# A change to a kernel

A Trainium2 kernel in raw Bass. Each change is traced through the code before it is run; then its result is given, and at the end why.

## The inputs

From the reference program:

~~~python
D_MODEL = 1024
BATCH = 1
SEQ = 1024
DEPTH = 2
GRID_W = 64
CTX_LEN = 256
CONV_WIDTH = 3
D_CONV = 512
N_DIFF_HEADS = 4
DIFF_QK_DIM = 64
DIFF_V_DIM = 128
D_ATTN = N_DIFF_HEADS * DIFF_V_DIM
N_FOURIER_GROUPS = 8
FOURIER_GROUP = D_MODEL // N_FOURIER_GROUPS
D_FF = 4 * D_MODEL
Q_BLOCK = 128
ROPE_BASE = 10000.0
LN_EPS = 1e-6
SUBLN_EPS = 1e-5
DEEPNORM_ALPHA = (2.0 * DEPTH) ** 0.25
DEEPNORM_BETA = (8.0 * DEPTH) ** -0.25
N_EVEN = (DEPTH + 1) // 2
N_ODD = DEPTH // 2
COL_CONV = 3 * D_CONV
COL_Q = N_DIFF_HEADS * 2 * DIFF_QK_DIM
COL_K = N_DIFF_HEADS * 2 * DIFF_QK_DIM
COL_V = D_ATTN
Q0 = COL_CONV
K0 = Q0 + COL_Q
V0 = K0 + COL_K
D_IN = V0 + COL_V
DEPTH_2 = 1
N_META = 16
D_MIX = D_MODEL
D_POOL = D_MIX // 4
POOL_WINDOWS = (2, 4, 8, 16)
POOL_GROUPS = len(POOL_WINDOWS)
POOL_GW = D_POOL // POOL_GROUPS
D_CONV_2 = D_MIX // 4
CONV_K = 31
D_RNN = D_MIX - D_POOL - D_CONV_2
RG_HEADS = 8
RG_HD = D_RNN // RG_HEADS
RG_CONV_K = 4
RG_C = 8.0
D_FF_2 = 4 * D_MODEL
def setup_inputs(seed=0):
    out = dict(first_inputs(seed))
    for name, value in second_inputs(seed + 1).items():
        if name != "x":
            out[name + "_2"] = value
    return out
def setup_inputs(seed=0):
    import zlib
    import numpy as np
    out = dict(_drawn_inputs(seed))
    spreads = {}
    factors = {'ctx': 4.651,
     'ada_b': 4.2,
     'lambda_qk': 8.0,
     'subln_g': 8.0,
     'convb_dw_b_2': 6.079,
     'convb_ln_g_2': 3.813,
     'convb_ln_b_2': 8.0,
     'rg_b_a_2': 31.682,
     'rg_b_x_2': 8.0,
     'pool_scale_2': 3.05}
    for name, (base, spread) in spreads.items():
        noise = np.random.default_rng([zlib.crc32(name.encode()), seed]).standard_normal(out[name].shape)
        drawn = base * np.exp(spread * noise) if base else spread * noise
        out[name] = __import__('jax').numpy.asarray(drawn.astype(out[name].dtype))
    for name, factor in factors.items():
        out[name] = (out[name] * factor).astype(out[name].dtype)
    return out
~~~

## The kernel

This version passes the check below. Parts that the changes do not touch are left out, as marked.

~~~python
import math
from contextlib import ExitStack
import numpy as np
import concourse.bass as bass
from concourse import mybir
P = 128
F32 = mybir.dt.float32
F32R = mybir.dt.float32r
ALU = mybir.AluOpType
ACT = mybir.ActivationFunctionType
AX_X = mybir.AxisListType.X
T = 1024
D = 1024
TT = T // P
KT = D // P
CH = 512
NCH = T // CH
TPC = CH // P
CTX = 256
# ... lines 20 to 22 left out
BLOCKS = D_FF // (P * FB)
# ... lines 24 to 27 left out
KEYS = T + CTX
# ... lines 29 to 31 left out
META = 16
TM = T + META
# ... lines 34 to 46 left out
def vector_columns():
    start, at, groups = {}, 0, []
    group, used = [], 0
    for name, rows in VECTORS:
        if used + rows > P:
            groups.append(used)
            at, group, used = at + used, [], 0
# ... lines 54 to 60 left out
        self.sem, self.step, self.of = sem, step, of
        self.count, self.value = 0, {}
    def inc(self, *key):
        self.count += self.step
        if key and key in self.value and self.value[key] != self.count:
            raise ValueError(f"{self.sem} {key} is signalled twice or in another order")
        self.value[key] = self.count
        return self.sem, self.step
    def also(self, *key):
        self.value[key] = self.count
    def at(self, *key):
        if key not in self.value and not self.of.counting:
            raise KeyError(f"{self.sem} {key}")
        return self.sem, self.value.get(key, 0)
# ... lines 75 to 79 left out
    def wait_ge(self, sem, value):
        if value > self.seen.get(id(sem), 0):
            self.seen[id(sem)] = value
            self.engine.wait_ge(sem, value)
class Ring:
# ... lines 85 to 89 left out
    def take(self, on, key, *free, slot=None):
        if slot is None:
            slot = self.n % self.size
            self.n = slot + 1
        for signal, of in self.free[slot]:
            on.wait_ge(*signal.at(*of))
        self.free[slot] = free
        self.where[key] = slot
        return slot
    def of(self, *key):
        return self.where.get(key, 0)
# ... lines 101 to 106 left out
    def __init__(self, pieces, after=None, gate=None, zero=False, size=UNIT, ada=None, att=None):
        self.pieces, self.after, self.gate, self.zero = pieces, after, gate, zero
        self.size, self.ada, self.att = size, ada, att
        self.spot, self.before, self.left_by = None, [], ()
class Kernel:
# ... lines 112 to 115 left out
        self.flags, self.freed, self.staged = [], {}, []
# ... lines 117 to 129 left out
    def place(self, name, at, shape, dtype=F32):
        return self.nc.alloc_sbuf_tensor_at(name, shape, dtype, offset=self.base + at)
    def allocate(self):
        self.base = (self.nc.sbuf_base + 31) // 32 * 32
        self.col_at, self.col_groups, n_cols = vector_columns()
        at = 0
# ... lines 136 to 148 left out
        self.small = sb("small", [P, N_SMALL, 16])
# ... lines 150 to 157 left out
        self.temp = [sb(f"temp{i}", [P, CH]) for i in range(5)]
# ... lines 159 to 163 left out
        self.U_lo = sb("U_lo", [P, NCH, KT, CH], F32R)
        self.U_hi = sb("U_hi", [P, NCH, KT, CH], F32R)
# ... lines 166 to 221 left out
        self.dw = [place(f"dw{i}", r_at + 2 * gated + i * 4 * TM, [P, TM]) for i in range(2)]
        xc_at = r_at + 2 * gated + 8 * TM
        self.xc = [place(f"xc{i}", xc_at + i * 4 * TM, [P, TM]) for i in range(4)]
# ... lines 225 to 229 left out
        self.psum = self.stack.enter_context(self.nc.psum_tensor("psum", [P, 8, CH], F32))
# ... lines 231 to 237 left out
        self.banks, self.act_temp, self.stages, self.smalls = Ring(8), Ring(3), Ring(4), Ring(N_SMALL)
# ... lines 239 to 242 left out
        self.gate_turned, self.pe_done, self.ada_taken = s("gate_turned"), s("pe_done"), s("ada_taken")
        self.cc_ok, self.rooted, self.hat_ok = s("cc_ok"), s("rooted"), s("hat_ok")
        self.taken, self.hi = s("taken"), s("hi")
# ... lines 246 to 251 left out
        self.ada_x_ok, self.mod_ok, self.lo, self.gated_ok = s("ada_x_ok"), s("mod_ok"), s("lo"), s("gated_ok")
        self.h_added, self.gate_spread = s("h_added"), s("gate_spread")
        self.dve_done, self.zeroed, self.dve_hat = s("dve_done"), s("zeroed"), s("dve_hat")
# ... lines 255 to 269 left out
    def columns(self, name, i=0, n=1):
        at = self.col_at[name] + i
        return self.cols[:, at:at + n]
    def bank(self, *key):
        return self.psum[:, self.banks.of(*key), :]
# ... lines 275 to 385 left out
        self.first, at = {}, 0
# ... lines 387 to 395 left out
    def place_units(self):
# ... lines 397 to 427 left out
        for u in self.split[:mix]:
            if u.att:
                what, h, i = u.att
                if what == "q":
                    last = [self.att["q", h - 1, i].s] if h else []
                elif h >= 2:
                    last = [self.att["k" if what == "k" else "v", h - 2, i].s]
                elif h == 1:
                    last = [conv + 11]
                else:
                    last = [conv + 8 + i if what == "k" else conv + 10]
# ... lines 439 to 444 left out
        name, blk, what, j = u.spot
# ... lines 446 to 462 left out
        u.before = [("product", (name, blk - 1), "6")] if blk and (what, j) == ("u", 1) else left[hi] + (left[lo] if early else [])
# ... lines 464 to 467 left out
        u.hi, u.lo = (self.page_r[:, page].rearrange("p a n -> p (a n)") for page in (hi, lo))
    def unit(self, name, i=0):
        return self.split[self.first[name] + i]
# ... lines 471 to 490 left out
    on = Waits(sp)
    a, at = k.a, 0
# ... lines 493 to 506 left out
def three_passes(pe, out, l_hi, l_lo, r_hi, r_lo, start, stop, read_between=False):
    pe.matmul(out, l_hi, r_hi, start=start, stop=False, skip_group_check=read_between)
    pe.matmul(out, l_hi, r_lo, start=False, stop=False, skip_group_check=read_between)
    return pe.matmul(out, l_lo, r_hi, start=False, stop=stop, skip_group_check=read_between)
def act_hi(k, act, on, hi, src, *key):
    return act.copy(hi, src).then_inc(*k.hi.inc(*key))
def dve_lo(k, dve, on, lo, src, hi, *key):
    on.wait_ge(*k.hi.at(*key))
    return dve.tensor_tensor(lo, src, hi.bitcast(F32), ALU.subtract).then_inc(*k.lo.inc(*key))
def act_weights(k, act, on, s):
    u, n = k.split[s], k.split[s].size
    if u.gate:
        on.wait_ge(*k.gated_ok.at(s))
    else:
        on.wait_ge(*k.landed(u))
    k.wait_left(on, u.before)
    act_hi(k, act, on, u.hi[:, 0:n], u.raw[:, 0:n], "w", s)
def dve_weights(k, dve, on, s):
    u, n = k.split[s], k.split[s].size
    on.wait_ge(*k.landed(u))
    if u.gate:
        on.wait_ge(*k.gate_ok.at(*u.gate))
        dve.tensor_tensor(u.raw, u.raw, k.row_gate[:], ALU.mult).then_inc(*k.gated_ok.inc(s))
        k.gated_ok.also("gate", *u.gate)
    k.wait_left(on, u.before)
    dve_lo(k, dve, on, u.lo[:, 0:n], u.raw[:, 0:n], u.hi[:, 0:n], "w", s)
    for v in k.beside.get(s, ()):
        dve_ada(k, dve, on, v, (k.row_g, k.row_b)[v.ada[1] % 2][:])
# ... lines 535 to 537 left out
    before = {4: 0, 5: 1, 6: 4, 7: 6}
# ... lines 539 to 570 left out
def dve_mod(k, dve, on, layer, part, conds=1):
# ... lines 572 to 580 left out
def pe_gate_row(k, pe, on, layer, which):
    banks = [k.banks.take(on, ("gate", layer, which, i), (k.gate_ok, (layer, which))) for i in range(2)]
# ... lines 583 to 636 left out
def pe_start(k, pe, on):
# ... lines 638 to 643 left out
    for n, part in enumerate((1, 0)):
        banks = [k.banks.take(on, ("ada row", part, half), (k.ada_row_ok, (part, half))) for half in range(2)]
# ... lines 646 to 682 left out
        scale, bias = scale_bias(k, P, False, "x", t)
# ... lines 684 to 703 left out
    at = 0
# ... lines 705 to 755 left out
def dve_turn_chunk(k, dve, on, stage, c, between=None):
# ... lines 757 to 777 left out
def pe_project(k, pe, on):
# ... lines 779 to 806 left out
        k.freed[u.s] = k.up_done, ("kc", h)
        if h == HEADS - 1:
            pe_ada_sum(k, pe, on, 0, 2, k.row_g)
    V = [k.unit("v", i) for i in range(4)]
# ... lines 811 to 823 left out
        k.freed[u.s] = k.up_done, ("v", TT + CTT - 1)
    for i in range(4):
        for part in range(3):
            m = 3 * i + part
            u = k.unit("conv", m)
            for c in range(NCH):
                freed = (k.dve_done, ("conv", m, c)) if part else (k.taken, ("conv", m, c))
# ... lines 831 to 846 left out
    scale, shift = (lambda i: k.mod[:, 0, 8 + i:9 + i]), (lambda i: k.mod[:, 0, i:i + 1])
# ... lines 848 to 995 left out
def act_att_unit(k, act, on, u):
    what, h, i = u.att
    KK, V = k.KK[h % 2], k.V[h % 2]
    on.wait_ge(*k.landed(u))
    k.wait_left(on, u.before)
    if what == "q":
        if h == 0:
            on.wait_ge(*k.up_done.at("v", TT + CTT - 1))
        last = act.copy(k.Q_hi[:, :, i * CH:(i + 1) * CH], u.raw[:].rearrange("p (c n) -> p c n", c=2))
    elif what == "k":
        last = act.copy(KK[:, i, 0:T], u.raw[:])
    elif what == "x":
        act.copy(KK[:, :, T:KEYS], u.raw[:, 0:2 * CTX].rearrange("p (c n) -> p c n", c=2))
        last = act.copy(V[:, 0, T:KEYS], u.raw[:, 2 * CTX:3 * CTX])
    else:
        last = act.copy(V[:, 0, 0:T], u.raw[:])
    last.then_inc(*k.hi.inc("w", u.s))
def low_att_unit(k, engine, on, u):
    what, h, i = u.att
    KK, V = k.KK[h % 2], k.V[h % 2]
# ... lines 1016 to 1019 left out
    if what == "q":
        s = slice(i * CH, (i + 1) * CH)
        last = engine.tensor_tensor(k.Q_lo[:, :, s], u.raw[:].rearrange("p (c n) -> p c n", c=2),
                                    k.Q_hi[:, :, s].bitcast(F32), ALU.subtract)
    elif what == "k":
        last = engine.tensor_tensor(KK[low, i, 0:T], u.raw[low, :], KK[low, i, 0:T].bitcast(F32), ALU.subtract)
    elif what == "x":
# ... lines 1027 to 1029 left out
        last = engine.tensor_tensor(V[:, 1, T:KEYS], u.raw[:, 2 * CTX:3 * CTX], V[:, 0, T:KEYS].bitcast(F32),
                                    ALU.subtract)
    else:
        last = engine.tensor_tensor(V[:, 1, 0:T], u.raw[:], V[:, 0, 0:T].bitcast(F32), ALU.subtract)
# ... lines 1034 to 1038 left out
    for part, (first, n) in enumerate(SCORE_PARTS):
# ... lines 1040 to 1045 left out
    (first, n), b = T_PARTS[part], T_BANKS[part]
# ... lines 1047 to 1085 left out
    k.banks.n = 0
# ... lines 1087 to 1101 left out
        first, n = T_PARTS[part]
        hi = k.PT_hi[:, first:first + n, :].rearrange("p k n -> p (k n)")
# ... lines 1104 to 1155 left out
        first, n = T_PARTS[part]
        hi, lo = (x[:, first:first + n, :].rearrange("p k n -> p (k n)") for x in (k.PT_hi, k.PT_lo))
# ... lines 1158 to 1223 left out
def pe_down_tile(k, pe, on, stage, tt, units, operands, ready):
    banks = [k.banks.take(on, ("down", stage, tt, half), (k.h_added, (stage, tt, half))) for half in range(2)]
# ... lines 1226 to 1257 left out
    for tt in range(TT):
        if tt in (2, 4):
# ... lines 1260 to 1264 left out
    for tt in range(TT):
# ... lines 1266 to 1284 left out
    for tt in range(TT):
        act_boundary(k, act, on, BOUNDARY[0], tt)
def dve_mix_out(k, dve, on):
# ... lines 1288 to 1290 left out
    dve.tensor_scalar(k.softplus[:, 7, 0:1], k.columns("subln_g"), 1.0 - LAM_INIT, None, ALU.mult).then_inc(
# ... lines 1292 to 1298 left out
    for tt in range(TT):
        if tt in (3, 5):
# ... lines 1301 to 1311 left out
    for tt in range(TT):
        dve_down_tile(k, dve, on, "mix1", tt, 1.0, ready)
        dve_boundary(k, dve, on, BOUNDARY[0], tt)
class Boundary:
    def __init__(self, name, down, rows, rms, scale, shift, from_u, fourier=False):
        self.name, self.down, self.rows, self.rms = name, down, rows, rms
        self.scale, self.shift, self.from_u, self.fourier = scale, shift, from_u, fourier
# ... lines 1319 to 1327 left out
        return self.from_u and tt in ((5,) if self.rows else (5, 7))
# ... lines 1329 to 1334 left out
    def place_free(self, k, on, tt):
        if self.held_back(tt):
            on.wait_ge(*k.down_done.at(self.down, TT - 1, 1))
        elif not self.from_u:
            on.wait_ge(*k.up_done.at(self.down, FB - 1, NCH - 1))
        elif self.name == "post0":
            on.wait_ge(*k.lo.at("u", "heads", 1, HEADS - 1))
        elif self.name == "post2":
            on.wait_ge(*k.pe_done.at("even", KT - 1))
        else:
            on.wait_ge(*k.lo.at("u", "y", NCH - 1, KT - 1))
    def u_free(self, k, on, c):
        if self.from_u:
            on.wait_ge(*k.down_done.at(self.down, TPC - 1 if c == 0 else TT - 1, 1))
        else:
            on.wait_ge(*k.up_done.at(self.down, FB - 1, NCH - 1))
# ... lines 1351 to 1368 left out
def pe_boundary(k, pe, on, b, tt):
    if tt == TT - 2 and not b.fourier:
        pe_turn_chunk(k, pe, on, b.name, 0, [b.place(k, t) for t in range(TPC)], lambda t: on.wait_ge(*b.hat(k, t)))
def pe_boundary_rest(k, pe, on, b):
    pe_turn_chunk(k, pe, on, b.name, 1, [b.place(k, t) for t in range(TPC, TT)], lambda t: on.wait_ge(*b.hat(k, t)))
# ... lines 1374 to 1427 left out
def dve_boundary(k, dve, on, b, tt):
    def gain(t):
        h = k.H[:, t, :]
        mean, scale = k.small[:, k.smalls.of(b.name, "post", t), 12:13], scale_bias(k, P, True, b.name, "post", t)[0]
# ... lines 1432 to 1434 left out
        dve.scalar_tensor_tensor(h, h, mean, k.row_g[:], ALU.subtract, ALU.mult).then_inc(*k.step.inc())
# ... lines 1436 to 1520 left out
QUARTER = {"1": (0, 0), "2": (0, 0), "6": (1, 0), "7": (1, 1), "5": (1, 1), "4": (1, 0), "3": (0, 1)}
# ... lines 1522 to 1547 left out
    at = k.first[name] + 2 * FB * (blk + 1) + j
    return at if at < len(k.split) else None
def pe_mlp(k, pe, on, name, before, after):
    for blk in range(BLOCKS):
# ... lines 1552 to 1566 left out
        for tt in range(TT):
            pe_down_tile(k, pe, on, stage, tt, downs, lambda j, tt: a_operands(k, j, tt),
                         lambda j, tt: on.wait_ge(*k.lo.at("a", stage, j, tt // TPC)))
# ... lines 1570 to 1582 left out
    at = k.banks.n
# ... lines 1584 to 1595 left out
    k.banks.n = (at + TPC) % 8
# ... lines 1597 to 1607 left out
    hi, src = (weight_part(k, p, 0), weight_sum(k, p)) if weights else (act_part(k, p, 0), act_sum(k, p))
# ... lines 1609 to 1628 left out
    for what in behind_tile(blk, q):
        if what in ("1", "2"):
# ... lines 1631 to 1638 left out
    for what in behind_tile(blk, q):
        if what in ("1", "2"):
# ... lines 1641 to 1653 left out
    at = ADA_LANDS[e]
# ... lines 1655 to 1668 left out
def act_mlp(k, act, on, name, before, after):
    for blk in range(BLOCKS):
        stage = (name, blk)
        last = blk == BLOCKS - 1
        for q, (i, c) in enumerate(up_order(blk)):
# ... lines 1674 to 1678 left out
            act.activation(k.temp[t][:], k.bank("up", stage, i, c), ACT.Relu).then_inc(*k.relu_done.inc(stage, i, c))
            square = k.act_page[:, FB + i if last else i, c]
            on.wait_ge(*k.relu_done.at(stage, i, c))
            act.activation(square, k.temp[t][:], ACT.Square).then_inc(*k.squared.inc(stage, i, c))
# ... lines 1683 to 1701 left out
        for tt in range(TT):
# ... lines 1703 to 1708 left out
def dve_fold(k, dve, on, stage, j):
# ... lines 1710 to 1715 left out
    dve.tensor_tensor(a[:, j, 1], a[:, j, 0], a[:, j, 1], ALU.subtract).then_inc(*k.folded.inc(stage, "7", j))
    on.wait_ge(*k.folded.now())
    dve.tensor_tensor(a[:, j, 0], total, a[:, j, 0], ALU.subtract).then_inc(*k.folded.inc(stage, "6", j))
    on.wait_ge(*k.folded.now())
    dve.tensor_tensor(a[:, j + 2, 0], a[:, j + 2, 0], a[:, j, 0], ALU.subtract).then_inc(*k.folded.inc(stage, "3", j))
# ... lines 1721 to 1723 left out
def dve_quarter_tile(k, dve, on, stage, p, t, alpha, ready):
    rows, cols = QUARTER[p]
    tt = rows * TPC + t
# ... lines 1727 to 1740 left out
def dve_mlp(k, dve, on, name, before, alpha, after):
    for blk in range(BLOCKS):
        stage = (name, blk)
        last = blk == BLOCKS - 1
# ... lines 1745 to 1765 left out
        if not last:
            if blk:
                ready = lambda tt: on.wait_ge(*k.h_added.at((name, blk - 1), "3", TPC - 1))
# ... lines 1769 to 1783 left out
        ready = lambda tt: on.wait_ge(*k.h_added.at((name, blk - 1), "3", TPC - 1))
        if name == "mlp0":
            dve_gate_row(k, dve, on, 1, 0)
        for tt in range(TT):
# ... lines 1788 to 1794 left out
def pool_products(k, pool, on, name, gate):
    for blk in range(BLOCKS - 1):
# ... lines 1797 to 1809 left out
        pool.tensor_tensor(b11, b12, b11, ALU.subtract).then_inc(*k.pool_folded.inc(stage, "5"))
        on.wait_ge(*k.pool_folded.now())
        pool.tensor_tensor(n, b22, b11, ALU.subtract).then_inc(*k.pool_folded.inc(stage, "6"))
        on.wait_ge(*k.pool_folded.now())
        pool.tensor_tensor(b12, b22, b12, ALU.subtract).then_inc(*k.pool_folded.inc(stage, "7"))
        on.wait_ge(*k.lo.at("weight", stage, "2"))
        on.wait_ge(*k.pool_folded.now())
        pool.tensor_tensor(b21, b21, n, ALU.subtract).then_inc(*k.pool_folded.inc(stage, "4"))
        on.wait_ge(*k.pool_folded.now())
        for p in ("7", "5", "4", "3"):
            on.wait_ge(*k.hi.at("weight", stage, p))
            pool.tensor_tensor(weight_part(k, p, 1), weight_sum(k, p), weight_part(k, p, 0).bitcast(F32),
                               ALU.subtract).then_inc(*k.pool_lo.inc("weight", stage, p))
# ... lines 1823 to 1832 left out
def act_odd_fold(k, act, on, t):
    on.wait_ge(*k.dve_done.at("odd fold", t))
    on.wait_ge(*k.up_done.at(("mlp0", BLOCKS - 1), FB - 1, NCH - 1))
    act_hi(k, act, on, odd_fold(k, 0, t), groups(k.fold_temp[t % 2][:]), "fold", t)
def dve_odd_fold(k, dve, on, t):
    b = BOUNDARY[1]
    if t == 0:
        on.wait_ge(*k.lo.at("a", ("mlp0", BLOCKS - 1), FB - 1, NCH - 1))
# ... lines 1841 to 1845 left out
    temp = k.fold_temp[t % 2]
    dve.tensor_tensor(temp[:], k.XF[:, t, :], k.XF[:, t + ODD_TILES, :], ALU.subtract).then_inc(
# ... lines 1848 to 1853 left out
def pool_folds(k, pool, on):
# ... lines 1855 to 1859 left out
    pool.tensor_tensor(x[4], x[0], x[2], ALU.subtract).then_inc(*k.pool_done.inc("even fold", 1, 0))
    pool.tensor_tensor(x[5], x[0], x[2], ALU.add).then_inc(*k.pool_done.inc("even fold", 0, 0))
    for which, src in ((1, x[4]), (0, x[5])):
        on.wait_ge(*k.hi.at("even fold", which, 0))
        on.wait_ge(*k.pool_done.at("even fold", which, 0))
        pool.tensor_tensor(even_fold(k, 1, 2 * which), groups(src), even_fold(k, 0, 2 * which).bitcast(F32),
                           ALU.subtract).then_inc(*k.pool_done.inc("even low", which))
def pe_fourier(k, pe, on):
    tables = [k.unit("table", i) for i in range(4)]
    banks = []
    for t in range(ODD_TILES):
# ... lines 1871 to 1873 left out
        at = t % 2 * CH
        for g in range(KT):
# ... lines 1876 to 1879 left out
            if t == ODD_TILES - 1:
                m.then_inc(*k.pe_done.inc("odd", g))
    for u in tables[0:2]:
        k.freed[u.s] = k.pe_done, ("odd", KT - 1)
    def evens(g):
# ... lines 1885 to 1895 left out
        m.then_inc(*k.pe_done.inc("even", g))
    def channels(g):
# ... lines 1898 to 1901 left out
        for half in range(2):
# ... lines 1903 to 1912 left out
            if half:
                m.then_inc(*k.pe_done.inc("y1", g))
# ... lines 1915 to 1919 left out
    k.freed[tables[2].s] = k.pe_done, ("even", KT - 1)
    k.freed[tables[3].s] = k.pe_done, ("y1", KT - 1)
# ... lines 1922 to 1925 left out
        for tt in range(TT):
# ... lines 1927 to 1946 left out
def act_fourier(k, act, on):
# ... lines 1948 to 1952 left out
    def odds(g):
        on.wait_ge(*k.pe_done.at("odd", g))
# ... lines 1955 to 1959 left out
    def evens(g):
        on.wait_ge(*k.pe_done.at("even", g))
        if g >= 2:
            on.wait_ge(*k.pe_done.at("y1", g - 2))
        for n, (src, dst) in enumerate(even_parts(k, 0, g)):
            act.activation(dst, src, ACT.Copy, scale=k.mod[:, 1, 8 + g:9 + g]).then_inc(*k.hi.inc("even", g, n))
    def channels(g):
        on.wait_ge(*k.pe_done.at("y1", g))
# ... lines 1968 to 1972 left out
    at = k.first["fout"]
# ... lines 1974 to 1987 left out
    for tt in range(TT):
        act_boundary(k, act, on, BOUNDARY[2], tt)
def dve_fourier(k, dve, on):
# ... lines 1991 to 1993 left out
    dve.tensor_tensor(x[6], x[1], x[3], ALU.subtract).then_inc(*k.dve_done.inc("even fold", 1, 1))
# ... lines 1995 to 2005 left out
    def odds(g):
        on.wait_ge(*k.hi.at("odd", g))
        dve.scalar_tensor_tensor(k.odd_lo[:, g], k.bank("odd", g).rearrange("p (a n) -> p a n", a=2),
                                 k.mod[:, 1, 8 + g:9 + g], k.odd_hi[:, g].bitcast(F32), ALU.mult,
                                 ALU.subtract).then_inc(*k.lo.inc("odd", g))
    def evens(g):
        scale = k.mod[:, 1, 8 + g:9 + g]
        on.wait_ge(*k.hi.at("even", g, 1))
        ends, first = k.bank("even", g)[:, 256::P], k.first_sum[:, g, :]
# ... lines 2015 to 2021 left out
        dve.tensor_tensor(e_lo[:, 0, ::2 * P], first, e_hi[:, 0, ::2 * P].bitcast(F32), ALU.subtract).then_inc(
# ... lines 2023 to 2030 left out
    at = k.first["fout"]
# ... lines 2032 to 2047 left out
        for tt in range(TT):
# ... lines 2049 to 2078 left out
IN2 = 14
POOLED = 8
GELU = 10
def in2_parts(m):
    return (0, 1, -1) if m < GELU else (0, 1)
IN2_ORDER = [(m, 0) for m in range(4)] + [(m, c) for m in range(4) for c in (1, -1)] + \
    [(m, c) for m in range(4, IN2) for c in in2_parts(m)]
# ... lines 2086 to 2095 stand in the diff
    return TAP_ORDER[first:first + TAPS_BEHIND.get(m, 0)]
def columns_of(buf, off, c):
    return buf[:, off:off + META] if c < 0 else buf[:, off + META + c * CH:off + META + (c + 1) * CH]
def in2_done(k, m, c):
    return k.up_done.at("meta", m) if c < 0 else k.up_done.at("post3", ("in2", m), c)
def in2_bank(k, m, c):
    return k.bank("meta", m)[:, 0:META] if c < 0 else k.bank("up", "post3", ("in2", m), c)
def y_part(k, j, c):
    if c < 0:
        return k.U_meta_hi[:, j, :], k.U_meta_lo[:, j, :]
    return k.U_hi[:, c, j, :], k.U_lo[:, c, j, :]
def rg_work(k, j):
    if j % 2 == 0:
        return k.gated[0][:, 0:TM], k.gated[1][:, 0:TM], k.cx[:, 0:TM]
    return k.work[:], k.dw[0][:], k.dw[1][:]
def rg_work_free(k, on, j):
    if j >= 2:
        on.wait_ge(*k.lo.at("u", "y", NCH - 1, 4 + j - 2))
    else:
        on.wait_ge(*k.lo.at("pooled", 1, NCH - 1))
        on.wait_ge(*k.lo.at("z", NCH - 1, 1))
def dw_temp(k, pair):
    return k.temp[3 + pair] if pair < 2 else k.temp[k.act_temp.of("dw", pair)]
def pooled_of(k, i):
    return (k.cx[:, 0:TM], k.work[:])[i]
def u_free_of_in2(k, on, c):
    on.wait_ge(*k.up_done.at("post3", ("in2", IN2 - 1), c))
def pe_turn_taps(k, pe, on):
    on.wait_ge(*k.dve_done.at("tap", CONV_K - 1, 0))
    on.wait_ge(*k.dve_done.at("tap", CONV_K - 1, 1))
    for pair in range(TPC):
        n = k.banks.take(on, ("dw", pair), (k.taken, ("dw", pair)))
        for i in range(2):
            for j in range(2):
                s = slice((2 * pair + i) * P, (2 * pair + i + 1) * P)
                last = pe.transpose(k.psum[:, n, (2 * i + j) * P:(2 * i + j + 1) * P], k.dw[j][:, s], k.ident[:])
        last.then_inc(*k.pe_done.inc("dw", pair))
def pe_turn_back(k, pe, on):
    for pair in range(TPC):
# ... lines 2135 to 2137 left out
        on.wait_ge(*k.taken.at("dw", pair))
        v = dw_temp(k, pair)
        for i in range(2):
            for j in range(2):
                at = (2 * (pair % 2) + i) * P
                last = pe.transpose(k.psum[:, back[j], at:at + P], v[:, (2 * i + j) * P:(2 * i + j + 1) * P], k.ident[:])
        last.then_inc(*k.pe_done.inc("back", pair))
def pe_mixers(k, pe, on):
    b = BOUNDARY[3]
    for m, c in IN2_ORDER:
        if (m, c) == (3, 0):
            pe_boundary_rest(k, pe, on, b)
        if (m, c) == (0, 1):
            on.wait_ge(*k.hat_ok.at("meta"))
            n = k.banks.take(on, ("meta",), (k.dve_done, ("meta",)))
            for j in range(KT):
                last = pe.transpose(k.psum[:, n, j * META:(j + 1) * META], k.meta_hat[:, j * P:(j + 1) * P],
                                    k.ident[0:META, 0:META])
            last.then_inc(*k.turned.inc("meta"))
# ... lines 2157 to 2160 left out
        u = k.unit("in2", m)
        freed = (k.dve_done if m in (2, 3) else k.taken), ("in2", m, c)
        if c >= 0:
            pe_up(k, pe, on, "post3", u, ("in2", m), c, freed)
            continue
        W_hi, W_lo = (x.rearrange("p (k m) -> p k m", k=KT) for x in (u.hi, u.lo))
        on.wait_ge(*k.lo.at("um"))
        n = k.banks.take(on, ("meta", m), freed)
        for j in range(KT):
            last = three_passes(pe, k.psum[:, n, 0:META], W_hi[:, j, :], W_lo[:, j, :], k.U_meta_hi[:, j, :],
                                k.U_meta_lo[:, j, :], j == 0, j == KT - 1)
        last.then_inc(*k.up_done.inc("meta", m))
# ... lines 2173 to 2196 stand in the diff
    for which in range(2):
        for c, at, size in RG_PARTS:
            hi, lo = y_part(k, 4 + j, c)
            on.wait_ge(*k.lo.at("xc", j, c))
            n = k.banks.take(on, ("gates", j, which, c), (k.taken, ("gates", j, which, c)))
            s = slice(which * 512 + j * P, which * 512 + (j + 1) * P)
            three_passes(pe, k.psum[:, n, 0:size], rg.hi[:, s], rg.lo[:, s], hi, lo, True, True).then_inc(
                *k.pe_done.inc("gates", j, which, c))
    if j == 3:
        k.freed[rg.s] = k.pe_done, ("gates", j, 1, 1)
def pe_out2(k, pe, on):
    units = [k.unit("out2", j) for j in range(KT)]
    ready = lambda first: lambda j, tt: on.wait_ge(*k.lo.at("u", "y", tt // TPC, first + j))
    for tt in range(TT):
        if tt in GATES_AT:
            pe_gates(k, pe, on, GATES_AT[tt])
        pe_down_tile(k, pe, on, "out20", tt, units[:FB], lambda j, tt: u_operands(k, 0, j, tt), ready(0))
    for tt in range(TT):
        pe_down_tile(k, pe, on, "out21", tt, units[FB:], lambda j, tt: u_operands(k, FB, j, tt), ready(FB))
        pe_boundary(k, pe, on, BOUNDARY[4], tt)
def act_mixers(k, act, on):
    b = BOUNDARY[3]
    at = k.first["in2"]
    on.wait_ge(*k.down_done.at(b.down, TT - 1, 1))
    sp = [k.softplus[:, i, :] for i in range(8)]
    act_root(k, act, on, META, "meta")
    scale, bias = scale_bias(k, META, True, "meta")
    on.wait_ge(*k.scaled.at("meta"))
    act.activation(k.meta_hat[:], k.meta_raw[:], ACT.Identity, bias=bias, scale=scale).then_inc(*k.hat_ok.inc("meta"))
    def normed_taps():
        for pair in range(TPC):
            if pair >= 2:
                k.act_temp.take(on, ("dw", pair), (k.pe_done, ("back", pair)))
            for i in range(2):
                act_root(k, act, on, P, "dw", 2 * pair + i)
            for i in range(2):
                scale, bias = scale_bias(k, P, False, "dw", 2 * pair + i)
                on.wait_ge(*k.scaled.at("dw", 2 * pair + i))
                s = slice(2 * i * P, 2 * (i + 1) * P)
                last = act.activation(dw_temp(k, pair)[:, s], k.bank("dw", pair)[:, s], ACT.Identity, bias=bias,
                                      scale=scale)
            last.then_inc(*k.taken.inc("dw", pair))
    for m, c in IN2_ORDER:
        if (m, c) == (0, 1):
            on.wait_ge(*k.dve_done.at("meta"))
            act_hi(k, act, on, k.U_meta_hi[:], k.temp[3][:, 0:KT * META].rearrange("p (k m) -> p k m", k=KT), "um")
# ... lines 2243 to 2251 left out
        elif 4 <= m < POOLED:
            on.wait_ge(*in2_done(k, m, c))
            if m > 4:
                on.wait_ge(*k.dve_done.at("xc", m - 5))
            act.copy(columns_of(k.cx, 3, c), in2_bank(k, m, c)).then_inc(*k.taken.inc("in2", m, c))
        elif POOLED <= m < GELU:
            on.wait_ge(*in2_done(k, m, c))
# ... lines 2259 to 2264 stand in the diff
        if c != in2_parts(m)[-1]:
            continue
        if m == 1:
            act.activation(sp[0], k.columns("rg_lambda_2", 0, 4), ACT.Abs).then_inc(*k.act_done.inc("abs"))
            on.wait_ge(*k.act_done.at("abs"))
            act.activation(sp[1], sp[0], ACT.Exp, scale=-1.0).then_inc(*k.act_done.inc("softplus"))
        act_weights(k, act, on, at + 5 + m)
        if m == 11:
            normed_taps()
        if m == 12:
            for c in range(NCH):
                for j in range(2):
                    on.wait_ge(*k.pe_done.at("back", 2 * c + 1))
# ... lines 2278 to 2306 stand in the diff
        on.wait_ge(*k.dve_done.at("xc", j))
        on.wait_ge(*k.up_done.at("meta", GELU - 1))
        u_free_of_in2(k, on, NCH - 1)
        for c, at, size in RG_PARTS:
            act_hi(k, act, on, y_part(k, 4 + j, c)[0], k.xc[j][:, at:at + size], "xc", j, c)
    elif what == "gates":
        rg_work_free(k, on, j)
        for which, dst, bias in ((0, w_r, "rg_b_a_2"), (1, w_t, "rg_b_x_2")):
            for c, at, size in RG_PARTS:
                on.wait_ge(*k.pe_done.at("gates", j, which, c))
                act.activation(dst[:, at:at + size], k.bank("gates", j, which, c)[:, 0:size], ACT.Sigmoid,
                               bias=k.columns(bias, j)).then_inc(*k.taken.inc("gates", j, which, c))
    elif what == "rates":
        on.wait_ge(*k.dve_done.at("rates"))
        on.wait_ge(*k.dve_done.at("ix", j))
        on.wait_ge(*k.taken.at("gates", j, 1, 1))
        act.activation(w_a, w_r, ACT.Exp, scale=k.softplus[:, 5, j:j + 1]).then_inc(*k.act_done.inc("exp", j))
        act.activation(w_t, w_r, ACT.Tanh, scale=k.softplus[:, 6, j:j + 1]).then_inc(*k.act_done.inc("tanh", j))
        on.wait_ge(*k.act_done.at("tanh", j))
        act.activation(w_r, w_a, ACT.Square).then_inc(*k.act_done.inc("a", j))
    elif what == "root":
        on.wait_ge(*k.dve_done.at("root", j))
        act.activation(w_r, w_r, ACT.Sqrt).then_inc(*k.act_done.inc("mult", j))
    else:
        on.wait_ge(*k.dve_done.at("h", j))
        for c in range(NCH):
            at = META + c * CH
# ... lines 2334 to 2348 stand in the diff
        act_boundary(k, act, on, BOUNDARY[4], tt)
def dve_mixers(k, dve, on):
    b = BOUNDARY[3]
    at = k.first["in2"]
    on.wait_ge(*k.down_done.at(b.down, TT - 1, 1))
    sp = [k.softplus[:, i, :] for i in range(8)]
    def chain(m):
        m.then_inc(*k.step.inc())
        on.wait_ge(*k.step.now())
    def softplus():
        lam = k.columns("rg_lambda_2", 0, 4)
# ... lines 2360 to 2372 left out
        dve.tensor_scalar(sp[6], sp[4], RG_C, None, ALU.mult).then_inc(*k.dve_done.inc("rates"))
    def pooling(i):
        x_t = pooled_of(k, i)
        s_a, s_b = k.gated
        for of in in2_parts(POOLED + i):
# ... lines 2378 to 2380 left out
        if i:
            on.wait_ge(*k.dve_done.at("pooling", 0))
# ... lines 2383 to 2389 left out
            chain(dve.tensor_tensor(s_b[64:P, 15:TM], s_a[64:P, 15:TM], s_a[64:P, 7:TM - 8], ALU.add))
            parts = ((0, s_a, 8), (64, s_b, 16))
        for p0, src, w in parts:
            last = dve.scalar_tensor_tensor(x_t[p0:p0 + 64, META:TM], src[p0:p0 + 64, META:TM], 1.0 / w,
                                            x_t[p0:p0 + 64, META:TM], ALU.mult, ALU.subtract)
        last.then_inc(*k.dve_done.inc("pooling", i))
    on.wait_ge(*k.meta_in.at())
# ... lines 2397 to 2402 stand in the diff
            on.wait_ge(*k.turned.at("meta"))
            dve.tensor_tensor(v, k.bank("meta")[:, 0:KT * META].rearrange("p (k m) -> p k m", k=KT), g,
                              ALU.mult).then_inc(*k.dve_done.inc("meta"))
            dve_lo(k, dve, on, k.U_meta_lo[:], v, k.U_meta_hi[:], "um")
        if (m, c) == (3, 0):
            dve_boundary_rest(k, dve, on, b)
            for buf in k.gated:
# ... lines 2410 to 2423 left out
        if 4 <= m < POOLED:
            j = m - 4
            dst = k.xc[j]
            for of in (0, 1, -1):
                on.wait_ge(*k.taken.at("in2", m, of))
            chain(dve.tensor_scalar(dst[:], k.cx[:, 0:TM], k.columns("rg_conv_w_2", j), k.columns("rg_conv_b_2", j),
                                    ALU.mult, ALU.add))
            for tap in range(1, RG_K):
                last = dve.scalar_tensor_tensor(dst[:], k.cx[:, tap:tap + TM], k.columns("rg_conv_w_2", 4 * tap + j),
                                                dst[:], ALU.mult, ALU.add)
                if tap < RG_K - 1:
                    chain(last)
            last.then_inc(*k.dve_done.inc("xc", j))
        for tap, g in taps(m):
            src, dst, w = k.gated[g], k.dw[g], k.columns("convb_dw_w_2", 2 * tap + g)
            if tap == 0:
                for of in (0, 1, -1):
                    on.wait_ge(*k.dve_done.at("in2", 2 + g, of))
                dve.tensor_scalar(dst[:, 0:T], src[:, 0:T], w, k.columns("convb_dw_b_2", g), ALU.mult,
# ... lines 2443 to 2447 left out
        dve_weights(k, dve, on, at + 5 + m)
        for raw_of, u in ((at + 11, k.unit("small")), (at + 12, k.unit("rg"))):
# ... lines 2450 to 2452 left out
        if m == 10:
            pooling(0)
        if m == 11:
            for pair in range(TPC):
                on.wait_ge(*k.pe_done.at("dw", pair))
                for i in range(2):
                    dve_measure(k, dve, on, k.bank("dw", pair)[:, 2 * i * P:2 * (i + 1) * P], P, 2 * P, False, "dw",
                                2 * pair + i)
# ... lines 2461 to 2491 stand in the diff
    if what == "xc":
        for c, at, size in RG_PARTS:
            hi, lo = y_part(k, 4 + j, c)
            dve_lo(k, dve, on, lo, xc[:, at:at + size], hi, "xc", j, c)
    elif what == "ix":
        on.wait_ge(*k.lo.at("xc", j, 1))
        on.wait_ge(*k.taken.at("gates", j, 1, 1))
        dve.tensor_tensor(xc[:], w_t, xc[:], ALU.mult).then_inc(*k.dve_done.inc("ix", j))
    elif what == "root":
        on.wait_ge(*k.act_done.at("a", j))
        dve.scalar_tensor_tensor(w_r, w_r, 1.0, w_t, ALU.add, ALU.mult).then_inc(*k.dve_done.inc("root", j))
    else:
        on.wait_ge(*k.act_done.at("mult", j))
        on.wait_ge(*k.dve_done.at("ix", j))
        dve.tensor_tensor(xc[:], xc[:], w_r, ALU.mult).then_inc(*k.step.inc())
        on.wait_ge(*k.step.now())
        dve.tensor_tensor_scan(w_r, w_a, xc[:], 0.0, ALU.mult, ALU.add).then_inc(*k.step.inc())
        on.wait_ge(*k.step.now())
        on.wait_ge(*k.gelu_back[j].at())
        s = slice(META, TM)
        dve.tensor_tensor(w_t[:, s], w_r[:, s], w_t[:, s], ALU.mult).then_inc(*k.dve_done.inc("h", j))
        on.wait_ge(*k.dve_done.at("h", j))
        for c in range(NCH):
            at = META + c * CH
# ... lines 2516 to 2527 stand in the diff
        dve_weights(k, dve, on, s)
    for tt in range(TT):
        dve_down_tile(k, dve, on, "out21", tt, 1.0, lambda tt: on.wait_ge(*k.h_added.at("out20", tt, 1)))
        dve_boundary(k, dve, on, BOUNDARY[4], tt)
def pool_mixers(k, pool, on):
    on.wait_ge(*k.down_done.at(BOUNDARY[3].down, TT - 1, 1))
    pool.dma_start(k.meta_raw[:], k.a["meta_tokens_2"]).then_inc(*k.meta_in.inc())
    for m in range(GELU, IN2):
        for c in in2_parts(m):
            t = k.act_temp.of("gelu", m, c)
            on.wait_ge(*k.taken.at("in2", m, c))
            pool.dma_start(k.d_gelu[m - GELU][:, c * CH:(c + 1) * CH], k.temp[t][:]).then_inc(
# ... lines 2540 to 2542 left out
    for j in range(4):
        on.wait_ge(*k.dve_done.at("root", j))
        pool.dma_start(rg_work(k, j)[1][:, META:TM], k.d_gelu[j]).then_inc(*k.gelu_back[j].inc())
def act_finish(k, act, on, tt):
    act_root(k, act, on, P, "final", tt)
    scale, bias = scale_bias(k, P, True, "final", tt)
# ... lines 2549 to 2559 left out
def pool_finish(k, pool, on):
    on.wait_ge(*k.lo.at("u", "y", NCH - 1, KT - 1))
# ... lines 2562 to 2565 left out
    for tt in range(TT):
        on.wait_ge(*k.dve_done.at("final", tt))
        pool.dma_start(out[:, tt, :], k.H[:, tt, :]).then_inc(*k.h_pool[tt].inc("out"))
    for tt in range(TT):
        on.wait_ge(*k.h_pool[tt].at("out"))
def tensor_program(k, pe):
    on = Waits(pe)
# ... lines 2573 to 2583 left out
    on = Waits(act)
# ... lines 2585 to 2595 left out
    on = Waits(dve)
# ... lines 2597 to 2607 left out
    on = Waits(pool)
# ... lines 2609 to 2680 left out
~~~

## The check

Each version is built for the chip and then run in the instruction-level simulator with its race detector on. The run must end, and the outputs must be finite and agree with the reference within bounds. A version can fail by a data race, a semaphore race, a deadlock, NaN or inf, wrong values, a read of memory that it has not written, or a refusal by the build. The simulator fills memory that was never written with NaN and refuses most reads of bytes that still belong to an earlier tile. The race detector takes semaphore waits and drains, with what follows from them, as order. Queue order serves between TensorE's matmuls and transposes, except in the row-tile case below; on another engine it does not order a compute instruction's write after an earlier compute instruction's read, whatever the distance. It also counts as data races, when nothing orders them, two engines on one PSUM bank and 32-partition quadrant, reads included; two matmuls from different row tiles of one tiling mode into one bank and quadrant; and two Pool instructions in which different Q7 cores both read or both write the same 16 partitions, the cores being counted from each operand's start partition. A wait on an engine's compute instruction covers its earlier compute instructions. Most reads of SBUF or PSUM bytes last written under another tensor's name are refused, padding included.

## Change 1, to the kernel above

~~~diff
--- before.py
+++ after.py
@@ -2086,10 +2086,10 @@
 TAP_ORDER = [(t, 0) for t in range(8)] + \
     [(t + 8 * (1 - g), g) for t in range(CONV_K) for g in (1, 0) if t + 8 * (1 - g) < CONV_K]
 TAPS_BEHIND = {2: 8, 3: 8, 4: 6, 5: 6, 6: 6, 7: 6, 8: 9, 9: 9, 10: 4}
-GATES_AT = {0: 0, 1: 1, 5: 2, 6: 3}
-RG_TURNS = {0: (("ix", 0),), 1: (("ix", 1), ("root", 0), ("xc", 2)), 2: (("root", 1), ("xc", 3), ("scan", 0)),
-            3: (("scan", 1),), 6: (("ix", 2),), 7: (("ix", 3), ("root", 2))}
-RG_LAST = (("root", 3), ("scan", 2), ("scan", 3))
+GATES_AT = {4: 2, 5: 3}
+RG_TURNS = {1: (("root", 0),), 2: (("root", 1), ("xc", 2), ("xc", 3)), 3: (("scan", 0),), 4: (("scan", 1),),
+            5: (("ix", 2),), 6: (("ix", 3), ("root", 2)), 7: (("root", 3),)}
+RG_LAST = (("scan", 2), ("scan", 3))
 RG_PARTS = ((-1, 0, META), (0, META, CH), (1, META + CH, CH))
 def taps(m):
     first = sum(n for of, n in TAPS_BEHIND.items() if of < m)
@@ -2173,24 +2173,28 @@
         k.freed[u.s] = k.up_done, ("meta", m)
     for m in range(GELU, IN2):
         k.freed[k.unit("in2", m).s] = k.up_done, ("post3", ("in2", m), NCH - 1)
+    pe_small(k, pe, on, 0)
+    for j in range(2):
+        pe_gates(k, pe, on, j)
+    pe_small(k, pe, on, 1)
+    k.freed[k.unit("small").s] = k.pe_done, ("group", 1, 1)
+def pe_small(k, pe, on, c):
     small = k.unit("small")
     on.wait_ge(*k.lo.at("w", small.s))
-    for c in range(NCH):
-        for j in range(2):
-            n = k.banks.take(on, ("pointwise", c, j), (k.lo, ("u", "y", c, 2 + j)))
-            for i in range(2):
-                s = slice(256 + i * 256 + j * P, 256 + i * 256 + (j + 1) * P)
-                hi, lo = y_part(k, 2 + i, c)
-                on.wait_ge(*k.lo.at("z", c, i))
-                last = three_passes(pe, k.psum[:, n, :], small.hi[:, s], small.lo[:, s], hi, lo, i == 0, i == 1)
-        last.then_inc(*k.pe_done.inc("pointwise", c))
+    for j in range(2):
+        n = k.banks.take(on, ("pointwise", c, j), (k.lo, ("u", "y", c, 2 + j)))
         for i in range(2):
-            hi, lo = y_part(k, i, c)
-            on.wait_ge(*k.lo.at("pooled", i, c))
-            n = k.banks.take(on, ("group", i, c), (k.taken, ("group", i, c)))
-            three_passes(pe, k.psum[:, n, :], small.hi[:, i * P:(i + 1) * P], small.lo[:, i * P:(i + 1) * P], hi, lo,
-                         True, True).then_inc(*k.pe_done.inc("group", i, c))
-    k.freed[small.s] = k.pe_done, ("group", 1, 1)
+            s = slice(256 + i * 256 + j * P, 256 + i * 256 + (j + 1) * P)
+            hi, lo = y_part(k, 2 + i, c)
+            on.wait_ge(*k.lo.at("z", c, i))
+            last = three_passes(pe, k.psum[:, n, :], small.hi[:, s], small.lo[:, s], hi, lo, i == 0, i == 1)
+    last.then_inc(*k.pe_done.inc("pointwise", c))
+    for i in range(2):
+        hi, lo = y_part(k, i, c)
+        on.wait_ge(*k.lo.at("pooled", i, c))
+        n = k.banks.take(on, ("group", i, c), (k.taken, ("group", i, c)))
+        three_passes(pe, k.psum[:, n, :], small.hi[:, i * P:(i + 1) * P], small.lo[:, i * P:(i + 1) * P], hi, lo,
+                     True, True).then_inc(*k.pe_done.inc("group", i, c))
 def pe_gates(k, pe, on, j):
     rg = k.unit("rg")
     on.wait_ge(*k.lo.at("w", rg.s))
@@ -2259,6 +2263,8 @@
             on.wait_ge(*k.dve_done.at("xc", 3))
             act.copy(columns_of(pooled_of(k, m - POOLED), 0, c), in2_bank(k, m, c)).then_inc(*k.taken.inc("in2", m, c))
         elif m >= GELU:
+            if (m, c) == (IN2 - 1, 1):
+                act_small_rows(k, act, on, 0)
             t = k.act_temp.take(on, ("gelu", m, c), (k.gelu_out[k.act_temp.n % 3], (m, c)))
             on.wait_ge(*in2_done(k, m, c))
             act.activation(k.temp[t][:], in2_bank(k, m, c), ACT.Gelu_apprx_tanh).then_inc(*k.taken.inc("in2", m, c))
@@ -2278,29 +2284,26 @@
                     act.activation(k.dw[j][:, c * CH:(c + 1) * CH], k.bank("back", c, j), ACT.Silu,
                                    bias=k.columns("convb_ln_b_2", j), scale=k.columns("convb_ln_g_2", j)).then_inc(
                         *k.taken.inc("z", c, j))
-    def rows(c):
-        u_free_of_in2(k, on, c)
-        for j in range(2):
-            on.wait_ge(*k.taken.at("z", c, j))
-            act_hi(k, act, on, k.U_hi[:, c, 2 + j, :], k.dw[j][:, c * CH:(c + 1) * CH], "z", c, j)
-    def mixed(c):
-        on.wait_ge(*k.pe_done.at("pointwise", c))
-        for j in range(2):
-            act_hi(k, act, on, k.U_hi[:, c, 2 + j, :], k.bank("pointwise", c, j), "u", "y", c, 2 + j)
-        for i in range(2):
-            t = k.act_temp.take(on, ("group", i, c), (k.lo, ("u", "y", c, i)))
-            on.wait_ge(*k.pe_done.at("group", i, c))
-            act.activation(k.temp[t][:], k.bank("group", i, c), ACT.Copy, scale=k.columns("pool_scale_2", i)).then_inc(
-                *k.taken.inc("group", i, c))
-            on.wait_ge(*k.taken.at("group", i, c))
-            act_hi(k, act, on, k.U_hi[:, c, i, :], k.temp[t][:], "u", "y", c, i)
-    rows(0)
-    rows(1)
-    act_rg(k, act, on, "xc", 0)
-    mixed(0)
-    act_rg(k, act, on, "xc", 1)
-    mixed(1)
-    act_weights(k, act, on, k.first["out2"] + 3)
+    for j in range(2):
+        act_rg(k, act, on, "xc", j)
+    act_small_rows(k, act, on, 1)
+    act_small(k, act, on, 0)
+def act_small_rows(k, act, on, c):
+    u_free_of_in2(k, on, c)
+    for j in range(2):
+        on.wait_ge(*k.taken.at("z", c, j))
+        act_hi(k, act, on, k.U_hi[:, c, 2 + j, :], k.dw[j][:, c * CH:(c + 1) * CH], "z", c, j)
+def act_small(k, act, on, c):
+    on.wait_ge(*k.pe_done.at("pointwise", c))
+    for j in range(2):
+        act_hi(k, act, on, k.U_hi[:, c, 2 + j, :], k.bank("pointwise", c, j), "u", "y", c, 2 + j)
+    for i in range(2):
+        t = k.act_temp.take(on, ("group", i, c), (k.lo, ("u", "y", c, i)))
+        on.wait_ge(*k.pe_done.at("group", i, c))
+        act.activation(k.temp[t][:], k.bank("group", i, c), ACT.Copy, scale=k.columns("pool_scale_2", i)).then_inc(
+            *k.taken.inc("group", i, c))
+        on.wait_ge(*k.taken.at("group", i, c))
+        act_hi(k, act, on, k.U_hi[:, c, i, :], k.temp[t][:], "u", "y", c, i)
 def act_rg(k, act, on, what, j):
     w_r, w_t, w_a = rg_work(k, j)
     if what == "xc":
@@ -2334,15 +2337,17 @@
             act_hi(k, act, on, k.U_hi[:, c, 4 + j, :], w_t[:, at:at + CH], "u", "y", c, 4 + j)
 def act_out2(k, act, on):
     at = k.first["out2"]
-    for first in (0, 2):
-        for what in ("gates", "rates", "root", "y"):
-            for j in (first, first + 1):
-                act_rg(k, act, on, what, j)
-            if first == 0 and what == "rates":
-                act_rg(k, act, on, "xc", 2)
-                act_rg(k, act, on, "xc", 3)
-            if first and what == "gates":
-                act_weights(k, act, on, at + 4)
+    for what, j in (("gates", 0), ("gates", 1), ("rates", 0)):
+        act_rg(k, act, on, what, j)
+    act_weights(k, act, on, at + 3)
+    for what, j in (("rates", 1), ("xc", 2), ("xc", 3), ("root", 0), ("root", 1)):
+        act_rg(k, act, on, what, j)
+    act_small(k, act, on, 1)
+    for what, j in (("y", 0), ("y", 1), ("gates", 2), ("gates", 3), ("rates", 2), ("rates", 3), ("root", 2), ("root", 3)):
+        act_rg(k, act, on, what, j)
+    act_weights(k, act, on, at + 4)
+    for j in (2, 3):
+        act_rg(k, act, on, "y", j)
     for s in range(at + 5, at + 9):
         act_weights(k, act, on, s)
     for tt in range(TT):
@@ -2397,6 +2402,8 @@
     dve_measure(k, dve, on, k.meta_raw[:], META, D, True, "meta")
     dve_scale(k, dve, on, META, True, "meta")
     for m, c in IN2_ORDER:
+        if (m, c) == (IN2 - 1, 1):
+            dve_small_rows(k, dve, on, 0)
         if (m, c) == (0, 1):
             v = k.temp[3][:, 0:KT * META].rearrange("p (k m) -> p k m", k=KT)
             g = k.columns("mix_norm_g_2", 0, KT).unsqueeze(2).to_broadcast([P, KT, META])
@@ -2461,31 +2468,26 @@
             for t in range(TT):
                 dve_scale(k, dve, on, P, False, "dw", t)
             pooling(1)
-    def rows(c):
-        s = slice(META + c * CH, META + (c + 1) * CH)
-        u_free_of_in2(k, on, c)
-        for i in range(2):
-            on.wait_ge(*k.dve_done.at("pooling", i))
-            hi, lo = y_part(k, i, c)
-            dve.tensor_copy(hi, pooled_of(k, i)[:, s]).then_inc(*k.dve_done.inc("pooled high", i, c))
-            on.wait_ge(*k.dve_done.at("pooled high", i, c))
-            dve.tensor_tensor(lo, pooled_of(k, i)[:, s], hi.bitcast(F32), ALU.subtract).then_inc(*k.lo.inc("pooled", i, c))
-        for j in range(2):
-            dve_lo(k, dve, on, k.U_lo[:, c, 2 + j, :], k.dw[j][:, c * CH:(c + 1) * CH], k.U_hi[:, c, 2 + j, :], "z", c, j)
-    def mixed(c):
-        for j in range(2):
-            dve_lo(k, dve, on, k.U_lo[:, c, 2 + j, :], k.bank("pointwise", c, j), k.U_hi[:, c, 2 + j, :], "u", "y", c,
-                   2 + j)
-        for i in range(2):
-            dve_lo(k, dve, on, k.U_lo[:, c, i, :], k.temp[k.act_temp.of("group", i, c)][:], k.U_hi[:, c, i, :], "u", "y",
-                   c, i)
-    rows(0)
-    rows(1)
-    dve_rg(k, dve, on, "xc", 0)
-    mixed(0)
-    dve_rg(k, dve, on, "xc", 1)
-    mixed(1)
-    dve_weights(k, dve, on, k.first["out2"] + 3)
+    for j in range(2):
+        dve_rg(k, dve, on, "xc", j)
+    dve_small_rows(k, dve, on, 1)
+    dve_small(k, dve, on, 0)
+def dve_small_rows(k, dve, on, c):
+    s = slice(META + c * CH, META + (c + 1) * CH)
+    u_free_of_in2(k, on, c)
+    for i in range(2):
+        on.wait_ge(*k.dve_done.at("pooling", i))
+        hi, lo = y_part(k, i, c)
+        dve.tensor_copy(hi, pooled_of(k, i)[:, s]).then_inc(*k.dve_done.inc("pooled high", i, c))
+        on.wait_ge(*k.dve_done.at("pooled high", i, c))
+        dve.tensor_tensor(lo, pooled_of(k, i)[:, s], hi.bitcast(F32), ALU.subtract).then_inc(*k.lo.inc("pooled", i, c))
+    for j in range(2):
+        dve_lo(k, dve, on, k.U_lo[:, c, 2 + j, :], k.dw[j][:, c * CH:(c + 1) * CH], k.U_hi[:, c, 2 + j, :], "z", c, j)
+def dve_small(k, dve, on, c):
+    for j in range(2):
+        dve_lo(k, dve, on, k.U_lo[:, c, 2 + j, :], k.bank("pointwise", c, j), k.U_hi[:, c, 2 + j, :], "u", "y", c, 2 + j)
+    for i in range(2):
+        dve_lo(k, dve, on, k.U_lo[:, c, i, :], k.temp[k.act_temp.of("group", i, c)][:], k.U_hi[:, c, i, :], "u", "y", c, i)
 def dve_rg(k, dve, on, what, j):
     w_r, w_t, w_a = rg_work(k, j)
     xc = k.xc[j]
@@ -2516,12 +2518,16 @@
             dve_lo(k, dve, on, k.U_lo[:, c, 4 + j, :], w_t[:, at:at + CH], k.U_hi[:, c, 4 + j, :], "u", "y", c, 4 + j)
 def dve_out2(k, dve, on):
     at = k.first["out2"]
+    for j in range(2):
+        dve_rg(k, dve, on, "ix", j)
+    dve_weights(k, dve, on, at + 3)
     for tt in range(TT):
         for what, j in RG_TURNS.get(tt, ()):
             dve_rg(k, dve, on, what, j)
-        if tt == TT - 1:
-            dve_weights(k, dve, on, at + 4)
+        if tt == TPC - 1:
+            dve_small(k, dve, on, 1)
         dve_down_tile(k, dve, on, "out20", tt, 1.0, lambda tt: on.wait_ge(*BOUNDARY[3].hat(k, tt)))
+    dve_weights(k, dve, on, at + 4)
     for what, j in RG_LAST:
         dve_rg(k, dve, on, what, j)
     for s in range(at + 5, at + 9):
~~~

### Trace

1. Hunks in order.
   - Tables: `GATES_AT` becomes {4: 2, 5: 3}. `RG_TURNS` and `RG_LAST` are reordered, and ix 0 and ix 1 leave the table.
   - PE: `pe_small(k, pe, on, c)` is split out, with order small 0, gates 0, gates 1, small 1. PSUM ring slots and `pe_done` counts move.
   - ACT mixers: `act_small_rows(0)` runs before the gelu of (13, 1). The tail becomes xc 0, xc 1, rows 1, small 0.
   - `act_out2`: a flat order, with weight unit `at + 3` after rates 0 and `act_small(1)` after root 1.
   - DVE mixers: `dve_small_rows(0)` at (13, 1), then the same tail as ACT.
   - `dve_out2`: ix 0, ix 1 and weights `at + 3` before the loop, `dve_small(1)` at tt 3, weights `at + 4` after the loop.

2. Are the early rows safe for U? At (13, 1) ACT and DVE write `U_hi[:, 0, 0..3]` and the lows, which the in2 products of c=0 read. `u_free_of_in2(k, on, c)` with c=0 waits for `up_done` of (13, 0). `IN2_ORDER` visits (13, 0) before (13, 1), and no later entry has c=0. The product still running reads `U[:, 1]`. The sources exist by then: z 0 comes from the m == 12 block, and `pooling(1)` follows m == 11; ACT waits `taken.at("z", c, j)` and DVE waits `dve_done.at("pooling", i)`.

3. Can that insertion stall? PE needs neither row for (13, 1). ACT waits only for PE's (13, 0) and its own z. DVE's `dve_lo` waits for ACT's high, which ACT issues ahead of its gelu. No ring is taken inside `act_small_rows`, so `k.act_temp.n % 3` in the gelu line still names the slot that `take` chooses.

4. PSUM ring of 8, numbered from small 0. It takes slots 0-3 (pointwise 0,1; group 2,3). Gates 0 takes 4,5,6,7,0,1 and gates 1 takes 2,3,4,5,6,7. Small 1 takes 0,1,2,3.
   - Gates 0 at slots 0,1 waits for lo (u, y, 0, 2) and (u, y, 0, 3), from `dve_small(0)`. That needs `act_small(0)`, which needs pointwise 0 and group 0, already issued by PE.
   - Gates 1 at slots 2,3 waits for taken group (0,0) and (1,0). At 4-7 it waits for taken gates 0, in `act_out2`.
   - ACT reaches gates 0 after `act_small(0)`. `rg_work_free` there waits for lo (pooled, 1, 1) and lo (z, 1, 1), both in `dve_small_rows(1)`, which DVE issues before `dve_small(0)` and which needs no PE gate.
   - Small 1 at 0,1 waits for the last two reads of gates 0, at 2,3 for the first two of gates 1. ACT's `act_out2` starts with those gates.
   There is no cycle.

5. Do gates 0 and 1 now overwrite live data? They write gated[0], gated[1], work and dw[0]. The last readers of work and dw[0] are the rows of c=1. The wait on lo (z, 1, 1) covers DVE's earlier instructions, and that low waited for ACT's high read of dw, so ACT's own earlier read is ordered as well. Pointwise 1 and group 1, still pending on PE, read U and not these buffers.

6. Weights `at + 3`. ACT issues them after gates 0, gates 1 and rates 0. Rates 0 waits for ix 0, and ix 0 waits for taken (gates, 0, 1, 1). DVE does ix 0, ix 1, then the low of `at + 3`. Should `u.before` name the small unit, its signal is group (1, 1), whose banks are all released by ACT's gates 0 and 1, already past. The exact contents of `u.before` are in left-out lines. Rg's signal, gates 3, cannot be what this unit waits for, since the passing code issued it before any gate.

7. Out20 on DVE, trip by trip.
   - tt 0: tile only; it needs lo (u, y, 0, 0..3), complete after `dve_small(0)`.
   - tt 1: root 0 waits for `a` 0 from rates 0.
   - tt 2: root 1, then xc 2 and xc 3, whose highs ACT issues after rates 1.
   - tt 3: scan 0 waits for mult 0, gelu_back 0 and the highs of y 0. ACT reaches y 0 after root 0, root 1 and `act_small(1)`.
   Does `act_small(1)` wait for DVE's later `dve_small(1)`? The temp ring of 3 runs gelu (13,1), group (0,0), group (1,0), then group (0,1) on gelu's slot and group (1,1) on the slot of (0,0). The frees are the Pool DMA of (13,1) and lo (u, y, 0, 0). Neither is in `dve_small(1)`, and the only banks involved are already issued. Scan 0 proceeds, then `dve_small(1)`, which ACT's highs already precede.

8. PE at the new gates. Tiles 0-3 take 8 banks. Gates 2, before tile 4, takes the banks of tiles 0, 1 and 2 and needs lo xc 2 (DVE tt 2). Tile 4 takes tile 3's banks and needs lo (u, y, 1, 0..3), from `dve_small(1)` ahead of DVE's tile 3. Gates 3 takes the banks of gates 2, which ACT releases once `rg_work_free(2)` sees lo (u, y, 1, 4), done in scan 0. Tile 5 takes tile 4's banks. Tile 6 takes the first two of gates 3, released after lo (u, y, 1, 5), done by scan 1 at DVE tt 4.

9. DVE continues: tt 5 ix 2 needs taken gates 2; tt 6 ix 3 and root 2 need gates 3 and rates 2; tt 7 root 3 needs rates 3. ACT's order gates 2, gates 3, rates 2, rates 3, root 2, root 3 meets them: rates 2 needs ix 2, rates 3 needs ix 3, root 3 needs DVE's root 3 before tile 7. Then ACT issues weights `at + 4`, and DVE takes the lows right after its loop. Out20 uses `units[:FB]`, FB being 4, so no tile waits for it.

10. Data reuse in the second pair. Gates 2 writes gated[1], which ACT's y 0 read; lo (u, y, 1, 4) followed that high. Its exp overwrites cx, read by DVE's scan 0, covered by the same wait. Pool's load into w_t waits for DVE root j; roots still issue 0, 1, 2, 3, Pool's order.

11. U reuse. `act_small(c)` overwrites `U_hi[:, c, 2 + j]` after pointwise c, whose count follows both j products, and `U_hi[:, c, i]` after group (i, c). Y j overwrites row 4 + j after ACT waited for every gate of j. The gates had waited for the xc lows, so DVE's reads are ordered too.

12. PSUM collisions. The Trainium skill's PSUM page counts reads against reads on one bank and quadrant. Pointwise banks are read by ACT, then by DVE only after `hi`; the bank is reissued after that low. Gates and group banks have ACT as sole reader. Semaphores: `hi`, `taken`, `lo`, `dve_done` and `pe_done` keep one incrementing engine each in the printed uses, so reordering shifts counts without adding a second source. No operand shapes change.

13. Weighing. The riskiest new access is gates 1 writing work and dw[0] while c=1 small products are outstanding; `on.wait_ge(*k.lo.at("z", NCH - 1, 1))` closes it. The riskiest wait is scan 0 ahead of `dve_small(1)`, closed by the temp ring frees. No fault found; unseen page placement is the remaining doubt, and a pass is forecast.

Verdict before the run: it passes the check (chance of passing: 85 in 100).

### Result

The version deadlocked.

~~~text
DeadlockException: Deadlock detected!
simulate(): machine quiescent with 9 timeline(s) still parked — deadlock:
  Core 0: DVE waits for PE, PE waits for DVE.
  Core 0: DVE is stuck at I-25520 (EventSemaphore, just before kernel.py:1245): down_done (Sem104) is 492 and must be >= 493. PE I-12829 (Matmult, kernel.py:510) would add 1, but comes 21 instructions after I-12808, where PE is stuck; 239 more instructions would add to it.
  Core 0: PE is stuck at I-12808 (EventSemaphore, just before kernel.py:508): lo (Sem128) is 583 and must be >= 586. DVE I-25534 (TensorTensor, kernel.py:515) would add 1, but comes 9 instructions after I-25520, where DVE is stuck; 159 more instructions would add to it.
  Core 0: SP is stuck at I-28441 (DMACopy, kernel.py:503): lo (Sem128) is 583 and must be >= 592. DVE I-25534 (TensorTensor, kernel.py:515) would add 1, but comes 9 instructions after I-25520, where DVE is stuck; 159 more instructions would add to it.
  Core 0: ACT is stuck at I-19715 (TensorCopy, kernel.py:512): dve_done (Sem132) is 181 and must be >= 182. DVE I-25531 (TensorTensor, kernel.py:2514) would add 1, but comes 7 instructions after I-25520, where DVE is stuck; 15 more instructions would add to it.
  Core 0: PL is stuck at I-27683 (DMACopy, kernel.py:2551): dve_done (Sem132) is 181 and must be >= 186. DVE I-25531 
~~~

## Trying a fix

DVE waits for down_done 493 and PE for lo 586. The next dve_done increment, at line 2514, is scan 0's, so DVE sits in out20 tile 2. Small 1 holds ring slots 0-3; tiles 0 and 1 take 4-7, so tile 2 takes slots 0 and 1. Pointwise 1 frees these by lo (u, y, 1, 2) and (u, y, 1, 3). Scan 0 would give lo 584 and 585, and `dve_small(k, dve, on, 1)` gives 586 first. The line `if tt == TPC - 1:` puts both behind DVE's tile 2, which waits for PE's tile 2. A repair can issue those lows before DVE's tile 2. They can follow root 1 and the xc pair, which ACT's `act_small(1)` needs. Slots 2 and 3 are freed by ACT, so no second move is needed.

~~~diff
--- before.py
+++ after.py
@@ -2525,5 +2525,5 @@
         for what, j in RG_TURNS.get(tt, ()):
             dve_rg(k, dve, on, what, j)
-        if tt == TPC - 1:
+        if tt == 2:
             dve_small(k, dve, on, 1)
         dve_down_tile(k, dve, on, "out20", tt, 1.0, lambda tt: on.wait_ge(*BOUNDARY[3].hat(k, tt)))
~~~

At tt 2 DVE issues root 1 and the xc lows, which let ACT reach `act_small(1)`; the small lows then free slots 0 and 1 before DVE waits for tile 2. Each low still follows its ACT high and the PE products. Scan 0 stays at tt 3, and lo counts are taken from keys. Gates 2 and 3 find their banks free in order. The remaining risk is a race or page wait in left-out lines that the deadlock hid. Chance of passing: 86 in 100.

The patched version passed the check.

The pass confirms that lows issued before tile 2 break the cycle; the patched version was not run on a chip. The patch cures the order and gives up only having these lows behind tile 2 and scan 0. Moving just the two pointwise lows would free the same banks. "root 1 and the xc pair, which ACT's `act_small(1)` needs" is half false: ACT waits there for DVE's roots, and DVE's xc lows release nothing it needs.

## Why change 1 failed

A ring slot passes on its last user's release, so that release has to come before the releasing engine waits for the product that retakes the bank. The rule comes from `banks.take` and the waits. Before change 1, `mixed(1)` finished ahead of `dve_out2`, so the lows preceded every tile. A chip, not run, would hang too: the Trainium skill's page on debugging hangs names unsatisfiable semaphore waits as a cause.

The trace in hindsight. Step 8 stopped short at "Tiles 0-3 take 8 banks." The count is right, and the step named whose banks gates 2, tile 4, gates 3 and tile 5 inherit, but not whose banks tiles 0-3 inherit, although step 4 had already placed small 1 in the ring. Step 12 even wrote that the pointwise bank "is reissued after that low", which is the wait that blocks.

Step 7's tt 2 entry listed root 1, xc 2 and xc 3 and omitted the tile's own PE side. Its tt 3 claim that "the only banks involved are already issued" holds for ACT's needs, but "Scan 0 proceeds" does not follow from it. Step 8 treated `dve_small(1)` as a data need of tile 4, and so found it early enough before tile 3. Setting `k.lo, ("u", "y", c, 2 + j)` in `pe_small` beside `if tt == TPC - 1` in `dve_out2` would have shown the cycle. Step 13's "No fault found" falls with it: the temp ring frees do keep scan 0 from waiting for `dve_small(1)`, but the wait that blocks is tile 2's.

To carry over. When work that releases PSUM banks is moved into a later loop on another engine, run the bank ring on past the last take and check that each inherited release is issued before that engine waits for the product that retakes the bank, or for anything that comes only after it.
